# A change to a kernel

A Trainium2 kernel in raw Bass. Each change is traced through the code before it is run; then its result is given, and at the end why.

## The inputs

From the reference program:

~~~python
D_MODEL = 2048
BATCH = 1
SEQ = 512
DEPTH = 1
DEC_BATCH = 8
DEC_SEQ = 4
PAST_LEN = 2048
PAGE_SIZE = 128
N_HEADS = 8
HEAD_DIM = 128
ATTN_WIDTH = N_HEADS * HEAD_DIM
N_KV_HEADS = 2
GROUP = N_HEADS // N_KV_HEADS
KV_WIDTH = N_KV_HEADS * HEAD_DIM
IDX_HEADS = 16
IDX_DIM = 64
TOPK_MAX = 256
QBLOCK = 128
ROPE_THETA = 10000.0
CONV_WIDTH = D_MODEL - ATTN_WIDTH
CONV_KERNEL = 31
D_FF = -(-8 * D_MODEL // (3 * 256)) * 256
EPS = 1e-6
SPLIT_SIZES = (ATTN_WIDTH, KV_WIDTH, KV_WIDTH, IDX_HEADS * IDX_DIM, IDX_DIM, IDX_HEADS, 2 * CONV_WIDTH)
IN_WIDTH = sum(SPLIT_SIZES)
kernel_name = 'dsa_conformer_hybrid_step'
_gather_rows = jax.vmap(lambda rows, idx: rows[idx])
_drawn_inputs = setup_inputs
def setup_inputs(seed: int = 0) -> dict:
    key = jax.random.key(seed)
    ks = jax.random.split(key, 20)
    f32 = jnp.float32
    n_pages = PAST_LEN // PAGE_SIZE
    n_pool = (DEC_BATCH * n_pages * 5) // 4
    def nrm(k, shape, s):
        return jax.random.normal(k, shape, f32) * s
    page_table = jax.random.permutation(ks[6], n_pool)[:DEC_BATCH * n_pages].reshape(DEC_BATCH, n_pages).astype(jnp.int32)
    return {
        'x_prompt': nrm(ks[0], (BATCH, SEQ, D_MODEL), 1.0),
        'x_sample': nrm(ks[1], (DEC_BATCH, DEC_SEQ, D_MODEL), 1.0),
        'cache_k': nrm(ks[2], (DEPTH, n_pool, PAGE_SIZE, N_KV_HEADS, HEAD_DIM), 1.0),
        'cache_v': nrm(ks[3], (DEPTH, n_pool, PAGE_SIZE, N_KV_HEADS, HEAD_DIM), 1.0),
        'cache_idx_k': nrm(ks[4], (DEPTH, n_pool, PAGE_SIZE, IDX_DIM), 1.0),
        'state_conv': nrm(ks[5], (DEPTH, DEC_BATCH, CONV_KERNEL - 1, CONV_WIDTH), 0.5),
        'page_table': page_table,
        'norm_attn': 1.0 + nrm(ks[7], (DEPTH, D_MODEL), 0.05),
        'w_in': nrm(ks[8], (DEPTH, D_MODEL, IN_WIDTH), D_MODEL ** -0.5),
        'conv_dw': nrm(ks[9], (DEPTH, CONV_KERNEL, CONV_WIDTH), CONV_KERNEL ** -0.5),
        'conv_dw_bias': nrm(ks[10], (DEPTH, CONV_WIDTH), 0.02),
        'conv_ln_g': 1.0 + nrm(ks[11], (DEPTH, CONV_WIDTH), 0.05),
        'conv_ln_b': nrm(ks[12], (DEPTH, CONV_WIDTH), 0.02),
        'w_out': nrm(ks[13], (DEPTH, D_MODEL, D_MODEL), D_MODEL ** -0.5),
        'norm_ffn': 1.0 + nrm(ks[14], (DEPTH, D_MODEL), 0.05),
        'w_gate': nrm(ks[15], (DEPTH, D_MODEL, D_FF), D_MODEL ** -0.5),
        'w_up': nrm(ks[16], (DEPTH, D_MODEL, D_FF), D_MODEL ** -0.5),
        'w_down': nrm(ks[17], (DEPTH, D_FF, D_MODEL), D_FF ** -0.5),
        'norm_final': 1.0 + nrm(ks[18], (D_MODEL,), 0.05),
    }
def setup_inputs(seed=0):
    import zlib
    import numpy as np
    out = dict(_drawn_inputs(seed))
    spreads = {}
    factors = {'conv_dw_bias': 3.185, 'conv_ln_b': 6.484}
    for name, (base, spread) in spreads.items():
        noise = np.random.default_rng([zlib.crc32(name.encode()), seed]).standard_normal(out[name].shape)
        drawn = base * np.exp(spread * noise) if base else spread * noise
        out[name] = __import__('jax').numpy.asarray(drawn.astype(out[name].dtype))
    for name, factor in factors.items():
        out[name] = (out[name] * factor).astype(out[name].dtype)
    return out
~~~

## The kernel

This version passes the check below. Parts that the changes do not touch are left out, as marked.

~~~python
from contextlib import ExitStack, contextmanager
import numpy as np
import concourse.bass as bass
from concourse import mybir
F32 = mybir.dt.float32
F32R = mybir.dt.float32r
BF16 = mybir.dt.bfloat16
I32 = mybir.dt.int32
ALU = mybir.AluOpType
ACT = mybir.ActivationFunctionType
AX = mybir.AxisListType
P = 128
D = 2048
SEQ = 512
B, T = 8, 4
NS = B * T
NT = SEQ + NS
HALF = NT // 2
KT = D // P
NH, NKV, HD = 8, 2, 128
GRP = NH // NKV
IH, ID = 16, 64
PAST, PAGE = 2048, 128
NPG = PAST // PAGE
CW_, CK = 1024, 31
CT = CW_ // P
DFF = 5632
EPS = 1e-6
KP_, KS_ = min(256, SEQ // 4), min(256, (PAST + T) // 4)
INVALID, TAKEN, MASKED = -3.0e38, -3.3e38, -1.0e30
ISCALE = float(ID) ** -0.5 * float(IH) ** -0.5
ASCALE = float(HD) ** -0.5
# ... lines 33 to 39 stand in the diff
RING = 4
IB = 4
SLOTS, RSLOTS = 16, 12
SPP = 2
# ... lines 44 to 46 left out
P_QI = 0
P_U = P_QI + 4
P_Q = P_U + 8
P_K = P_Q + 4
P_V = P_K + 1
P_OUT = P_V + 1
P_FFN = P_OUT + KT // 2
P_CH = CJ + KT // 2
P_ALL = P_FFN + CH * P_CH
M_U, M_OUT, M_FFN, M_ALL = 2 * P_U + 1, 2 * P_OUT + 1, 2 * P_FFN + 1, 2 * P_ALL + 1
NCONST = 14
SEG = PAST // 4
SGW = SEG + NS
RB = 32
NB = SGW // RB
PAD = 16
NSK = PAST + NS
SW = [P * (i + 1) for i in range(4)]
SO = [0, 0, 256, 640]
BO = [0, 128, 384, 768]
# ... lines 67 to 70 left out
        self.fill = p + (2 + q) // RING + 1
        self.first = isinstance(p, int) and self.n < RING
class Chain:
    def __init__(self, eng, sem):
        self.eng, self.sem, self.n, self.reg = eng, sem, 0, 0
    def link(self, ins):
        ins.then_inc(self.sem, 1)
        self.n += 1
        self.eng.wait_ge(self.sem, self.n + self.reg)
# ... lines 80 to 87 left out
def build(nc, a, o):
    with ExitStack() as ctx:
        def sem(name):
            return ctx.enter_context(nc.semaphore(name))
        base = -(-nc.sbuf_base // 32) * 32
        ctx.enter_context(nc.sbuf_tensor("fence", [P, 53194], F32))
        def at(name, shape, dt, offset):
            return nc.alloc_sbuf_tensor_at(name, shape, dt, offset=base + offset)
# ... lines 96 to 101 left out
        ident = at("ident", [P, P], F32, C0)
# ... lines 103 to 107 left out
        S0 = C0 + 2816
# ... lines 109 to 112 left out
        biasP = at("biasP", [P, 1280], BF16, S0 + 31040)
# ... lines 114 to 118 left out
        kiT = at("kiT", [P, NT], F32, S0 + 47552)
        scP = at("scP", [P, 1152], F32, S0 + 49728)
        scS = at("scS", [P, SGW], F32, S0 + 54336)
# ... lines 122 to 129 left out
        R0 = S0 + 62656
# ... lines 131 to 135 left out
        rowselF = at("rowselF", [P, 2, P], F32, R0 + 24576)
        causF = at("causF", [P, P], F32, R0 + 25600)
# ... lines 138 to 140 left out
        vecA = at("vecA", [16, P], F32, S0 + 30208)
        cwN = at("cwN", [CK, CW_], F32, S0 + 26112)
        diag = at("diag", [P, 5, P], F32, S0 + 45376)
        idxN = at("idxN", [P, IB, NPG, ID], F32, R0)
# ... lines 145 to 150 stand in the diff
        hsel = at("hsel", [IH, P], F32, S0 + 30080)
        tsel = at("tsel", [P, NS], F32, S0 + 30592)
        tailm = at("tailm", [NS, NS], F32, S0 + 30720)
        rt = at("rt", [P, NT], F32, R0 + 23936)
        gbuf = at("gbuf", [P, SEQ + CK - 1 + B * (CK - 1 + T)], F32, R0)
        y = at("y", [P, CT, NT], F32, R0 + 3264)
        ga = at("ga", [P, NT], F32, R0 + 20672)
        sg = at("sg", [P, NT], F32, R0 + 22848)
        tg = at("tg", [P, P], F32, R0 + 26112)
        stN = at("stN", [120, 2, CW_], F32, S0)
        stT = at("stT", [P, CT, B * (CK - 1)], F32, S0 + 8192)
# ... lines 162 to 168 stand in the diff
        rl = at("rl", [P, NT], F32, S0 + 23936)
        sq = at("sq", [P, 2, NT], F32, S0 + 49728)
        pP = at("pP", [P, 3, SEQ], F32, S0 + 36672)
        pPT = at("pPT", [P, 2, 4, P], F32, S0 + 42816)
        ring_pages = at("ring_pages", [P, RSLOTS, 4, 256], F32, 0)
        own_pages = at("own_pages", [P, SLOTS - RSLOTS, 4, 256], F32, R0)
        late_pages = at("late_pages", [P, 4, 4, 256], F32, S0)
        kpT = [at("kpT0", [P, 2, NKV, 512], F32, R0 + 16384), at("kpT1", [P, 2, NKV, 512], F32, S0 + 54336)]
# ... lines 177 to 193 left out
        page = at("page", [P, B * NPG], I32, R0 + 27136)[64:65, :]
        m8 = at("m8", [P, 4, 8], F32, S0 + 36416)
        ps = ctx.enter_context(nc.psum_tensor("ps", [P, 8, 512], F32))
# ... lines 197 to 199 left out
        s_ev = sem("s_ev")
# ... lines 201 to 208 left out
        s_dve, s_pool = sem("s_dve"), sem("s_pool")
        s_wt, s_wtc = sem("s_wt"), sem("s_wtc")
        s_is, s_ir, s_ia = sem("s_is"), sem("s_ir"), sem("s_ia")
        s_caus = sem("s_caus")
        s_page = sem("s_page")
        s_ik = [sem(f"s_ik{i}") for i in range(IB)]
        s_iks = [sem(f"s_iks{i}") for i in range(IB)]
        s_it, s_ic = sem("s_it"), sem("s_ic")
        s_dt, s_dr, s_hs, s_xs = sem("s_dt"), sem("s_dr"), sem("s_hs"), sem("s_xs")
        s_st, s_stt, s_stc = sem("s_st"), sem("s_stt"), sem("s_stc")
        s_sg, s_conv, s_tg, s_tt, s_co = sem("s_sg"), sem("s_conv"), sem("s_tg"), sem("s_tt"), sem("s_co")
        s_tap, s_add = sem("s_tap"), sem("s_add")
        s_smul, s_ssum = sem("s_smul"), sem("s_ssum")
        s_topk = sem("s_topk")
        s_bias = sem("s_bias")
# ... lines 224 to 256 left out
        ic = a["cache_idx_k"][0]
        NPOOL = ic.shape[0]
        block = ctx.enter_context(nc.Block())
        def halves(ap):
            return ap.rearrange("p (h n) -> p h n", h=2)
# ... lines 262 to 270 left out
        def pv_bank(kv):
            rows = ps[:, (4, 7)[kv], 0:P].rearrange("p (b v g t) -> p b v g t", b=4, v=NKV, g=GRP)
            return rows[:, :, kv, :, :].rearrange("p b g t -> p g b t")
        def mixed(x, kv, g):
            c0 = SEQ + 4 * T * g
            return x[:, GRP * kv:GRP * kv + GRP, c0:c0 + 4 * T].rearrange("p g (b t) -> p g b t", b=4)
        def rows_out(eng, dst, src, last, width, sem_done):
            eng.copy(dst[:, 0:4, :], src.rearrange("p (i d) -> p i d", i=4))
            eng.copy(dst[0:NS, 4, :], last).then_inc(sem_done, 1)
# ... lines 280 to 292 stand in the diff
            s = n % SLOTS if n < 48 else n - 44
            return ring_pages[:, s, :, :] if s < RSLOTS else own_pages[:, s - RSLOTS, :, :]
        def turned_keys(q, kv):
# ... lines 296 to 298 left out
        def page_numbers(eng, g, k0, k1):
            at0 = [64 * g + NPG * (m % 4) + 4 * (m // 4) for m in range(16)]
            return [[eng.value_load(page[0:1, p + k:p + k + 1], min_val=0, max_val=NPOOL - 1) for k in range(k0, k1)]
                    for p in at0]
        def page_chunks(eng, k0, k1, landed, late):
            eng.wait_ge(s_page, 16)
            numbers = page_numbers(eng, 0, k0, k1)
            eng.wait_ge(s_mm, 2 * M_OUT)
            for n in list(range(48)) + list(range(60, 64)) + list(range(48, 60)):
                g, v = n // 32, n // 16 % 2
                if n == 32:
                    numbers = page_numbers(eng, 1, k0, k1)
                if n == RSLOTS:
                    eng.wait_ge(s_mix, CT)
                if SLOTS <= n < 48:
                    eng.wait_ge(s_chunk, 2 * (n - SLOTS + 1))
                elif 48 <= n < 60:
                    eng.wait_ge(s_chunk, 2 * (n - 12 + 1))
                for k in range(k0, k1):
                    eng.dma_start(page_slot(n)[:, k, :],
                                  (kc, vc)[v][bass.ds(numbers[n % 16][k - k0], 1), :, :].rearrange("a s d -> (a s) d")
                                  ).then_inc(landed[n % SLOTS] if n < 60 else late, 16)
        @block.sync
        def _(sp):
            def load(u, src, k=UK, cols=P):
                if not u.first:
                    sp.wait_ge(s_lo, u.n - RING + 1)
                sp.dma_start(raw[:, u.slot, 0:k, 0:cols], src).then_inc(s_raw[u.slot], 16)
            def col(w, c, hf):
                return w[:, UK * hf:UK * hf + UK, bass.ds(c, P)]
            sp.dma_start(ident[:, :], a["c_ident"]).then_inc(s_vec, 16)
            sp.dma_start(vecA[:, :], a["norm_attn"][0].rearrange("(k p) -> k p", p=P)).then_inc(s_vec, 16)
            for i in range(5):
                sp.dma_start(xN[i][0:tok[i], :], x_rows[i]).then_inc(s_xn[i], 16)
            sp.wait_ge(s_xn[3], 16)
# ... lines 334 to 338 left out
            with sp.Fori(1, 4) as i:
                for q in range(4):
                    load(Unit(P_QI + i, q), col(w_in, COL_QI + 256 * i + P * (q // 2), q % 2))
            def conv_input(i):
                for q in range(4):
# ... lines 344 to 351 stand in the diff
                for q in range(4):
                    load(Unit(P_Q + i, q), col(w_in, COL_Q + 256 * i + P * (q // 2), q % 2))
            for q in range(8):
                load(Unit(P_K, q), col(w_in, COL_K + P * (q // 2), q % 2))
            page_chunks(sp, 0, SPP, s_pg, s_late)
            def residual(i, s):
                sp.dma_start(xTr[:, s, :], xT_dram[:, bass.ds(2 * i + s, 1), :].rearrange("p a n -> p (a n)")
                             ).then_inc(s_xr[s], 16)
            sp.wait_ge(s_chunk, 2 * 36)
            for q in range(4):
                load(Unit(P_OUT, q), col(w_out, P * (q // 2), (1 - q, q % 2)[q // 2]))
            sp.wait_ge(s_sp[0], 32)
            sp.wait_ge(s_sp[1], 32)
            sp.wait_ge(s_gl, 4)
            for s in range(2):
                residual(0, s)
            with sp.Fori(1, 8) as i:
                for q in range(4):
                    load(Unit(P_OUT + i, q), col(w_out, 256 * i + P * (q // 2), q % 2))
                    if q % 2:
                        sp.wait_ge(s_ev, M_OUT + 2 * i + q // 2 - 1)
                        residual(i, q // 2)
            sp.dma_start(gfN[:, :], a["norm_final"].rearrange("(k p) -> k p", p=P)).then_inc(s_gf, 16)
# ... lines 375 to 385 left out
            for i in range(5):
                dst = o["y_prompt"][0][P * i:P * i + P, :] if i < 4 else o["y_sample"].rearrange("b t d -> (b t) d")
                for half, done, n in ((0, s_ya, 2 * i + 4), (1, s_yd, 2 * i + 2)):
                    sp.wait_ge(done, n)
                    sp.dma_start(dst[:, D // 2 * half:D // 2 * half + D // 2],
                                 yo[0:tok[i], i, D // 2 * half:D // 2 * half + D // 2]).then_inc(s_yo, 16)
            sp.wait_ge(s_yo, 160)
            sp.wait_ge(s_kio, 32)
            sp.wait_ge(s_cvo, 48)
            sp.wait_ge(s_ko, 32)
            sp.wait_ge(s_vo, 32)
        @block.gpsimd
        def _(pool):
# ... lines 399 to 403 left out
            pool.dma_start(page, a["page_table"].rearrange("(o b) n -> o (b n)", o=1)).then_inc(s_page, 16)
            nc.gpsimd.memset(ones[:, :], 1.0).then_inc(s_pool, 1)
            nc.gpsimd.memset(qpad[:, :, :, :], 0.0).then_inc(s_pool, 1)
            nc.gpsimd.memset(stat[:, :], EPS).then_inc(s_pool, 1)
# ... lines 408 to 413 left out
                pool.wait_ge(s_xe, 5 * (kb + 1))
                pool.dma_start(xT_dram[:, 4 * kb:4 * kb + 4, :], xT[:, kb % 2, :, :]).then_inc(s_sp[kb % 2], 16)
            pool.wait_ge(s_xl, 20)
# ... lines 417 to 433 stand in the diff
            pool.wait_ge(s_wtc, 2)
            pool.dma_start(stN[:, :, :], a["state_conv"][0].rearrange("(a b) s c -> (b s) a c", a=2)).then_inc(s_st, 16)
            pool.dma_start(o["conv_sample"][0][:, 0:CK - 1 - T, :], a["state_conv"][0][:, T:CK - 1, :]
# ... lines 437 to 441 left out
            def tap_sums(c, a0, a1):
                for k in range(max(a0, 1), a1):
                    n = (NA - 1) * c + k
# ... lines 445 to 451 stand in the diff
                    pool.wait_ge(s_ssum, 2 * c)
                for t in range(T):
                    nc.gpsimd.tensor_tensor(tapS[:, :, t, :], gs[:, :, t:t + CK], cw[:, bass.ds(c, 1), :].to_broadcast(
                        [P, B, CK]), ALU.mult).then_inc(s_smul, 1)
            pool.wait_ge(s_lo, 4 * P_U + 6)
            for q in range(4):
                low(Unit(P_U, 4 + q))
# ... lines 459 to 467 left out
            pool.wait_ge(s_co, CT)
# ... lines 469 to 471 left out
            def lows(p):
# ... lines 473 to 480 left out
            for c in range(CT):
                nc.gpsimd.tensor_tensor(y[:, c, :], y[:, c, :], rl[:, :], ALU.mult).then_inc(s_yn, 1)
# ... lines 483 to 492 left out
        def _(act):
# ... lines 494 to 504 left out
            act.wait_ge(s_pool, 3)
            act.wait_ge(s_ct, 1)
            nc.scalar.copy(vec[:, 0:16], ps[:, 0, 0:16]).then_inc(s_cc, 1)
# ... lines 508 to 534 left out
            nc.scalar.copy(vec[:, 16:56], ps[:, 4, 0:40]).then_inc(s_cc, 1)
            nc.scalar.copy(cw[:, :, :], ps[:, 5, 0:CT * CK].rearrange("p (c k) -> p c k", c=CT)).then_inc(s_cc, 1)
            for q in range(4, 6):
                hi(Unit(-1, 2 + q))
            def hi4(p):
                for q in range(4):
# ... lines 541 to 546 stand in the diff
                    act.wait_ge(s_is, n + 1)
                    if n >= 2:
                        act.wait_ge(s_ia, n - 1)
                    nc.scalar.activation(rel[:, n % 2, 0:SW[i]], ps[:, 4 + n % 4, 0:SW[i]], ACT.Relu).then_inc(s_ir, 1)
                    n += 1
            act.wait_ge(s_nt, 1)
            act.wait_ge(s_xl, 20)
# ... lines 554 to 576 stand in the diff
            def state_rows(c):
                act.wait_ge(s_tt, c + 1)
                nc.scalar.copy(cout[:, bass.ds(c * P, P)], ps[0:CK - 1 + NS, 6, 0:P]).then_inc(s_co, 1)
            def tap_products(c, a0, a1):
                for k in range(a0, a1):
                    if k >= 3:
                        act.wait_ge(s_add, (NA - 1) * c + k - 2)
# ... lines 584 to 590 stand in the diff
                act.wait_ge(s_tg, i)
                if not (isinstance(i, int) and i == 1):
                    act.wait_ge(s_conv, CN * (i - 1))
                for q in range(4):
                    tap_products(i - 1, NA * q // 4, NA * (q + 1) // 4)
                    hi(Unit(P_U + i, 4 + q))
            def conv_step(i):
                conv_highs(i)
                sigmoid_gate(M_U + 2 * i + 1)
# ... lines 600 to 625 left out
            act.wait_ge(s_ysl, CT)
            act.wait_ge(s_mm, 2 * M_OUT)
            for c in range(CT):
                nc.scalar.copy(xhi[:, 8 + c, :], y[:, c, :]).then_inc(s_yh, 1)
# ... lines 630 to 760 left out
        def _(dve):
            ve = nc.vector
            ch = Chain(dve, s_dve)
# ... lines 764 to 767 left out
            def x_low(n):
                kb, i = divmod(n, 5)
                dve.wait_ge(s_xh, n + 1)
                dst = (slice(None), slice(4 * kb, 4 * kb + 4), slice(P * i, P * i + tok[i]))
# ... lines 772 to 823 left out
            def rope(dst, slot, m, before, cos, sin, width):
# ... lines 825 to 827 left out
                for p0 in range(0, P, r):
                    q0 = p0 + r if p0 // r % 2 == 0 else p0 - r
                    ins = ve.tensor_tensor(rt2[p0:p0 + r], acc(slot, q0, q0 + r), sin[p0:p0 + r], ALU.mult)
                ins.then_inc(s_ev, 1)
                dve.wait_ge(s_ev, m + 1)
                ve.tensor_tensor(dst, dst, rt2, ALU.add).then_inc(s_proj, 1)
            def pair(p, first, second, mid=None, lows=True):
                if lows:
                    lo(Unit(p, 4))
                    lo(Unit(p, 5))
                dve.wait_ge(s_mm, 4 * p + 4)
                first()
                if mid:
                    mid()
                if lows:
                    lo(Unit(p, 6))
                    lo(Unit(p, 7))
                dve.wait_ge(s_mm, 4 * p + 6)
                second()
# ... lines 847 to 854 left out
            ve.tensor_scalar(wiP[:, :, :], ps[:, 7, 0:64].rearrange("p (i h) -> p i h", i=4), ISCALE, None, ALU.mult
                             ).then_inc(s_wtc, 1)
            dve.wait_ge(s_wtc, 1)
            n = 0
            for i in range(1, 4):
                for hh in range(IH):
                    dve.wait_ge(s_ir, n + 1)
                    dst = scP[:, SO[i]:SO[i] + SW[i]]
                    if hh == 0:
                        ve.tensor_scalar(dst, rel[:, n % 2, 0:SW[i]], wiP[:, i, 0:1], None, ALU.mult).then_inc(s_ia, 1)
                    else:
                        dve.wait_ge(s_ia, n)
                        ve.scalar_tensor_tensor(dst, rel[:, n % 2, 0:SW[i]], wiP[:, i, hh:hh + 1], dst,
# ... lines 868 to 879 stand in the diff
                r = slice(64 * par, 64 * par + 64)
                for b in range(B):
                    last = ve.scalar_tensor_tensor(wsel[r, b, par, T * b:T * b + T], ps[r, 7, T * b:T * b + T],
                                                   ISCALE, tsel[r, T * b:T * b + T], ALU.mult, ALU.mult)
            last.then_inc(s_wtc, 1)
# ... lines 885 to 892 stand in the diff
                for i in range(1, 4):
# ... lines 894 to 912 stand in the diff
            def taps(c, k0, k1):
                for k in range(k0, k1):
                    wk = cw[:, bass.ds(c, 1), k]
                    if k == 0:
                        ve.tensor_scalar(even_taps, gbuf[:, 0:SEQ], wk, vec[:, bass.ds(32 + c, 1)], ALU.mult, ALU.add
                                         ).then_inc(s_conv, 1)
                    elif k == 1:
                        ve.tensor_scalar(odd_taps, gbuf[:, 1:1 + SEQ], wk, None, ALU.mult).then_inc(s_conv, 1)
                    else:
                        dst = odd_taps if k % 2 else even_taps
                        dve.wait_ge(s_conv, CN * c + k - 1)
                        ve.scalar_tensor_tensor(dst, gbuf[:, k:k + SEQ], wk, dst, ALU.mult, ALU.add
                                                ).then_inc(s_conv, 1)
            def convolved(c):
                taps(c, ND // 2, ND)
                ys = y[:, bass.ds(c, 1), SEQ:NT].rearrange("p a n -> p (a n)")
                dve.wait_ge(s_smul, T * c + T)
                ve.reduce_sum(ys, tapS[:, :, :, :].rearrange("p b t k -> p (b t) k"), AX.X).then_inc(s_ssum, 1)
                dve.wait_ge(s_ssum, 2 * c + 1)
                ve.tensor_scalar(ys, ys, vec[:, bass.ds(32 + c, 1)], None, ALU.add).then_inc(s_ssum, 1)
                yp = y[:, bass.ds(c, 1), 0:SEQ].rearrange("p a n -> p (a n)")
                dve.wait_ge(s_conv, CN * c + ND)
                dve.wait_ge(s_add, (NA - 1) * c + NA - 1)
                ve.tensor_tensor(yp, odd_taps, y2[:, :], ALU.add).then_inc(s_conv, 1)
                dve.wait_ge(s_conv, CN * c + ND + 1)
                ve.tensor_tensor(yp, even_taps, yp, ALU.add).then_inc(s_conv, 1)
            def gated(c):
                if not (isinstance(c, int) and c == 0):
                    dve.wait_ge(s_conv, CN * c)
                ve.tensor_copy(gs[:, :, 0:CK - 1], stT[:, bass.ds(c, 1), :].rearrange("p a (b s) -> p (a b) s", b=B))
                dve.wait_ge(s_sg, c + 1)
                ve.tensor_tensor(gbuf[:, CK - 1:CK - 1 + SEQ], ga[:, 0:SEQ], sg[:, 0:SEQ], ALU.mult)
                ch.link(ve.tensor_tensor(gs[:, :, CK - 1:], ga[:, SEQ:].rearrange("p (b t) -> p b t", b=B),
                                         sg[:, SEQ:].rearrange("p (b t) -> p b t", b=B), ALU.mult))
                if not (isinstance(c, int) and c == 0):
                    dve.wait_ge(s_tt, c)
                ve.tensor_copy(tg[:, 0:CK - 1], gbuf[:, SEQ:SEQ + CK - 1])
                ve.tensor_copy(tg[:, CK - 1:CK - 1 + NS].rearrange("p (b t) -> p b t", b=B), gs[:, :, CK - 1:]).then_inc(s_tg, 1)
            def plain(dst, slot):
                ve.tensor_tensor(dst, acc(slot), rs2, ALU.mult).then_inc(s_ev, 1)
            def topk_sample(first, rounds):
                with dve.Fori(0, rounds) as r:
                    topk_round(first + r)
            def topk_round(r):
                ve.max(m8[:, 0, :], scS[:, :]).then_inc(s_topk, 1)
                dve.wait_ge(s_topk, T0 + 2 * r + 1)
                ve.tensor_copy(tops[:, bass.ds(8 * r, 8)], m8[:, 0, :])
                ve.match_replace(scS[:, :], m8[:, 0, :], scS[:, :], TAKEN).then_inc(s_topk, 1)
                topk_waits(T0 + 2 * r + 2)
            def pair_lists():
                for s in range(1, 4):
                    last = ve.tensor_copy(lists[:, s - 1, :], tops[NS * s:NS * s + NS, :])
# ... lines 965 to 975 left out
            def cut_value():
# ... lines 977 to 980 left out
                for s in range(1, 4):
                    last = ve.tensor_copy(vn[NS * s:NS * s + NS, 0:1], vn[0:NS, 0:1])
# ... lines 983 to 989 left out
            def running_counts(k):
                d = 1 << k
                src, dst = cum[k % 2], cum[1 - k % 2]
                ch.link(ve.tensor_tensor(dst[:, :, PAD:], src[:, :, PAD:], src[:, :, PAD - d:PAD + RB - d], ALU.add))
            def block_counts():
                ch.link(ve.tensor_copy(blk[:, 0, PAD:], cum[1][:, :, PAD + RB - 1]))
                for k in range(5):
                    d = 1 << k
                    src, dst = blk[:, k % 2, :], blk[:, 1 - k % 2, :]
                    ch.link(ve.tensor_tensor(dst[:, PAD:], src[:, PAD:], src[:, PAD - d:PAD + NB - d], ALU.add))
            def segment_needs():
                for s in range(3):
                    last = ve.tensor_copy(sel4[:, s:s + 1], blk[NS * s:NS * s + NS, 1, PAD + NB - 1:PAD + NB])
# ... lines 1003 to 1005 left out
                for s in range(4):
                    last = ve.tensor_copy(vn[NS * s:NS * s + NS, 1:2], need4[:, s:s + 1])
                ch.link(last)
            def chosen_bias():
                rank, mark = cum[1][:, :, PAD:], cum[0][:, :, PAD:]
                keys = scK[:, :].rearrange("p (b n) -> p b n", b=NB)
                ch.link(ve.tensor_tensor(rank, rank, blk[:, 1, PAD - 1:PAD - 1 + NB].unsqueeze(2).to_broadcast([P, NB, RB]),
                                         ALU.add))
                ch.link(ve.tensor_scalar(rank, rank, vn[:, 1:2], None, ALU.is_le))
                ch.link(ve.scalar_tensor_tensor(mark, keys, vn[:, 0:1], rank, ALU.is_equal, ALU.mult))
                ch.link(ve.scalar_tensor_tensor(rank, keys, vn[:, 0:1], mark, ALU.is_gt, ALU.max))
# ... lines 1017 to 1038 stand in the diff
            topk_sample(R1, 4)
            R1 += 4
            rope_pair(P_Q + 1, qT, 2, 11, c1, s1, HD, lows=False)
            topk_sample(R1, 2)
            R1 += 2
            dve.wait_ge(s_sums, 2)
            ve.tensor_scalar(halves(mu[:, :]), ps[:, 6:8, 0:HALF], 1.0 / CW_, None, ALU.mult).then_inc(s_mu, 1)
# ... lines 1046 to 1054 stand in the diff
                pair_lists()
                sort_lists(128)
            def first_counts():
                equal_marks()
# ... lines 1059 to 1063 left out
            rope_pair(P_Q + 3, qT, 6, 15, c1, s1, HD, mid=join_lists, lows=False)
# ... lines 1065 to 1076 left out
            for kv in range(NKV):
                last = ve.tensor_copy(
                    qpad[:, :, kv, 16 * kv:16 * kv + 16].rearrange("p b (g t) -> p g b t", g=GRP),
                    qT[:, GRP * kv:GRP * kv + GRP, SEQ:NT].rearrange("p g (b t) -> p g b t", b=B))
            last.then_inc(s_qp, 1)
            for x in range(32 + 4):
                if x < 32:
# ... lines 1084 to 1090 left out
                    ve.tensor_scalar(stat[:, 24 + x % 4:25 + x % 4], stat[:, 36 + x % 4:37 + x % 4], -ASCALE, None,
                                     ALU.mult).then_inc(s_nm, 1)
# ... lines 1093 to 1164 left out
            def ffn_dve(c, last):
# ... lines 1166 to 1179 left out
                def add(j, s):
# ... lines 1181 to 1212 left out
        def _(pe):
# ... lines 1214 to 1232 left out
            def pair(p):
                tile(p, 0)
                tile(p, 1)
            pe.wait_ge(s_vec, 16 * 2)
            te.transpose(ps[:, 0, 0:16], vecA[:, :], ident[0:16, 0:16]).then_inc(s_ct, 1)
# ... lines 1238 to 1251 left out
            for kb in range(4):
# ... lines 1253 to 1258 left out
                if kb == 2:
                    pe.wait_ge(s_pool, 1)
# ... lines 1261 to 1267 left out
                    te.transpose(ps[:, 4, 0:40], vecN[:, :], ident[0:40, 0:40])
                    for c in range(CT):
                        ins = te.transpose(ps[:, 5, CK * c:CK * c + CK], cwN[:, P * c:P * c + P], ident[0:CK, 0:CK])
                    ins.then_inc(s_ct, 1)
            tile(P_QI, 1)
            with pe.Fori(1, 4) as i:
                pair(P_QI + i)
            pe.wait_ge(s_proj, 1)
# ... lines 1276 to 1281 stand in the diff
            for i in range(1, 4):
                for hh in range(IH):
                    if n >= 4:
                        pe.wait_ge(s_ir, n - 3)
                    p0 = 64 * (hh % 2)
                    te.matmul(ps[:, 4 + n % 4, 0:SW[i]], qT[p0:p0 + 64, hh // 2, P * i:P * i + P],
                              kiT[p0:p0 + 64, 0:SW[i]], start=True, stop=True).then_inc(s_is, 1)
                    n += 1
            pe.wait_ge(s_ir, 3 * IH)
            for i in range(4):
                te.transpose(ps[:, 4, ID * i:ID * i + ID], kiT[0:64, P * i:P * i + P], ident[0:64, 0:64])
# ... lines 1293 to 1344 stand in the diff
            def new_state(c):
                pe.wait_ge(s_tg, c + 1)
                if not (isinstance(c, int) and c == 0):
                    pe.wait_ge(s_co, c)
                te.transpose(ps[:, 6, 0:P], tg[:, :], ident[:, :]).then_inc(s_tt, 1)
            pair(P_U)
            with pe.Fori(1, CT) as i:
                tile(P_U + i, 0)
# ... lines 1353 to 1358 left out
            pe.wait_ge(s_conv, CN * CT)
            pe.wait_ge(s_ssum, 2 * CT)
            pe.wait_ge(s_co, CT)
# ... lines 1362 to 1367 left out
            for c in range(CT):
# ... lines 1369 to 1372 left out
                ins.then_inc(s_sqm, 1) if c < CT - 1 else ins.then_inc(s_sums, 1)
# ... lines 1374 to 1438 left out
            for g in range(2):
# ... lines 1440 to 1442 left out
                for c in range(5):
                    w = SEG if c < 4 else NS
                    r0, c0 = NS * min(c, 3), SEG * (c // 4)
# ... lines 1446 to 1474 left out
                for c in range(4):
# ... lines 1476 to 1485 left out
                    for k in range(4):
                        for b in range(4):
                            ins = te.matmul(ps[32 * b:32 * b + 32, 7, 0:256], pST[:, 4 * c + k, 32 * b:32 * b + 32],
                                            page_slot(n0 + b)[:, k, :], start=(c == 0 and k == 0), stop=False,
                                            skip_group_check=True)
# ... lines 1491 to 1568 left out
def constants():
# ... lines 1570 to 1572 left out
    for n, width in ((0, HD), (2, ID)):
        half = width // 2
# ... lines 1575 to 1606 left out
~~~

## The check

Each version is built for the chip and then run in the instruction-level simulator with its race detector on. The run must end, and the outputs must be finite and agree with the reference within bounds. A version can fail by a data race, a semaphore race, a deadlock, NaN or inf, wrong values, a read of memory that it has not written, or a refusal by the build. The simulator fills memory that was never written with NaN and refuses most reads of bytes that still belong to an earlier tile.

## Change 1, to the kernel above

~~~diff
--- before.py
+++ after.py
@@ -33,7 +33,7 @@
 COL_Q, COL_K, COL_V, COL_QI, COL_KI = 0, 1024, 1280, 1536, 2560
 COL_U = COL_KI + ID + IH
 KIW = ID + IH
-EARLY = 12
+FIRST = 11
 NA = 10
 ND = CK - NA
 CN = ND + 2
@@ -145,6 +145,8 @@
         idxT = at("idxT", [P, 2, NPG // 2, P], F32, R0 + 16384)
         kiN = at("kiN", [P, 5, ID], F32, R0 + 24576)
         rel = at("rel", [P, 2, 512], F32, S0 + 17408)
+        relI = [rel, at("rel1", [P, 2, 512], F32, S0 + 54336)]
+        relT = at("relT", [64, B, NS], F32, R0 + 25856)
         wT = at("wT", [IH, NT], F32, S0 + 21760)
         qiS = at("qiS", [P, B, 2, IH, T], F32, S0 + 23936)
         wsel = at("wsel", [P, B, 2, NS], F32, S0 + 28032)
@@ -162,7 +164,7 @@
         cout = at("cout", [CK - 1 + NS, CW_], F32, S0 + 26880)
         tapS = at("tapS", [P, B, T, CK], F32, S0 + 17408)
         y2 = at("y2", [P, SEQ], F32, S0 + 21760)
-        tap = at("tap", [P, 2, SEQ], F32, S0 + 49728)
+        tap = [at("tap0", [P, SEQ], F32, S0 + 47552), at("tap1", [P, SEQ], F32, S0 + 59712)]
         vT = at("vT", [P, NKV, NT], F32, S0 + 49728)
         kN = at("kN", [P, 5, 256], F32, S0 + 38848)
         mu = at("mu", [P, NT], F32, S0 + 21760)
@@ -280,13 +282,21 @@
         def store_rows(eng, prompt, sample, src, sem_done):
             eng.dma_start(prompt.rearrange("(i p) d -> p i d", p=P), src[:, 0:4, :]).then_inc(sem_done, 16)
             eng.dma_start(sample, src[0:NS, 4, :]).then_inc(sem_done, 16)
-        def index_pages(eng, b, g0, g1, landed):
-            if b >= IB:
-                eng.wait_ge(s_it, 2 * (b - IB + 1))
-            with eng.Fori(g0, g1) as g:
+        def index_pages(eng, b, landed):
+            with eng.Fori(0, NPG) as g:
                 pg = eng.value_load(page[0:1, bass.ds(b * NPG + g, 1)], min_val=0, max_val=NPOOL - 1)
                 eng.dma_start(idxN[:, b % IB, bass.ds(g, 1), :].rearrange("p a d -> p (a d)"),
                               ic[bass.ds(pg, 1), :, :].rearrange("a s d -> (a s) d")).then_inc(landed[b % IB], 16)
+        def index_numbers(eng, g0):
+            return [[eng.value_load(page[0:1, b * NPG + g:b * NPG + g + 1], min_val=0, max_val=NPOOL - 1)
+                     for g in range(g0, g0 + NPG // 2)] for b in range(IB, B)]
+        def late_index_pages(eng, numbers, g0, landed):
+            for b in range(IB, B):
+                eng.wait_ge(s_it, 2 * (b - IB + 1))
+                for g in range(NPG // 2):
+                    eng.dma_start(idxN[:, b % IB, g0 + g, :],
+                                  ic[bass.ds(numbers[b - IB][g], 1), :, :].rearrange("a s d -> (a s) d")
+                                  ).then_inc(landed[b % IB], 16)
         def page_slot(n):
             if n >= 60:
                 return late_pages[:, n - 60, :, :]
@@ -344,8 +354,8 @@
                     load(Unit(P_U + i, q), col(w_in, COL_U + P * i + CW_ * (q // 2), q % 2))
             conv_input(0)
             sp.wait_ge(s_page, 16)
-            for b in range(IB, B):
-                index_pages(sp, b, NPG // 2, NPG, s_iks)
+            numbers = index_numbers(sp, NPG // 2)
+            late_index_pages(sp, numbers, NPG // 2, s_iks)
             with sp.Fori(1, 8) as i:
                 conv_input(i)
             with sp.Fori(0, 4) as i:
@@ -417,17 +427,20 @@
             pool.wait_ge(s_ssq, 5)
             pool.wait_ge(s_caus, 1)
             pool.wait_ge(s_ct, 2)
+            nc.gpsimd.memset(wsel[:, :, :, :], 0.0).then_inc(s_pool, 1)
+            nc.gpsimd.memset(qiS[:, :, :, :, :], 0.0).then_inc(s_pool, 1)
             for dst, name in ((hsel, "c_hsel"), (tsel, "c_tsel"), (tailm, "c_tail")):
                 pool.dma_start(dst[:, :], a[name]).then_inc(s_const, 16)
             pool.wait_ge(s_page, 16)
-            for b in range(B):
-                index_pages(pool, b, 0, NPG if b < IB else NPG // 2, s_ik)
-                if b == IB - 1:
-                    pool.wait_ge(s_ia, 3 * IH)
-                    for i in range(1, 4):
-                        v = scP[:, SO[i] + SW[i] - P:SO[i] + SW[i]]
-                        nc.gpsimd.affine_select(out=v, in_=v, compare_op=ALU.is_ge, fill=INVALID, base=0,
-                                                pattern=[[-1, P]], channel_multiplier=1).then_inc(s_pool, 1)
+            for b in range(IB):
+                index_pages(pool, b, s_ik)
+            numbers = index_numbers(pool, 0)
+            pool.wait_ge(s_ia, 3 * IH)
+            for i in range(1, 4):
+                v = scP[:, SO[i] + SW[i] - P:SO[i] + SW[i]]
+                nc.gpsimd.affine_select(out=v, in_=v, compare_op=ALU.is_ge, fill=INVALID, base=0,
+                                        pattern=[[-1, P]], channel_multiplier=1).then_inc(s_pool, 1)
+            late_index_pages(pool, numbers, 0, s_ik)
             pool.wait_ge(s_nc, 1)
             store_rows(pool, o["idx_k_prompt"][0, 0], o["idx_k_sample"][0].rearrange("b t d -> (b t) d"), kiN, s_kio)
             pool.wait_ge(s_is, 3 * IH)
@@ -445,7 +458,7 @@
                     pool.wait_ge(s_tap, NA * c + k + 1)
                     if k >= 2:
                         pool.wait_ge(s_add, n - 1)
-                    nc.gpsimd.tensor_tensor(y2[:, :], y2[:, :], tap[:, (k - 1) % 2, :], ALU.add).then_inc(s_add, 1)
+                    nc.gpsimd.tensor_tensor(y2[:, :], y2[:, :], tap[(k - 1) % 2][:, :], ALU.add).then_inc(s_add, 1)
             def sampled_products(c):
                 pool.wait_ge(s_tg, c + 1)
                 if not (isinstance(c, int) and c == 0):
@@ -541,6 +554,19 @@
                     hi(Unit(p, 4 + q))
             with act.Fori(0, 4) as i:
                 hi4(P_QI + i)
+            def keys_turned(b, g):
+                act.wait_ge(s_it, 2 * b + g + 1)
+                if b >= 2:
+                    act.wait_ge(s_dt, 2 * (b - 1) + 1)
+                nc.scalar.copy(idxT[:, b % 2, 4 * g:4 * g + 4, :], ps[:, g, :].rearrange("p (k n) -> p k n", k=4)
+                               ).then_inc(s_ic, 1)
+            def relu_scores(b, c):
+                act.wait_ge(s_dt, 2 * b + c + 2)
+                if b >= 2:
+                    act.wait_ge(s_hs, 2 * (b - 1) + 1)
+                nc.scalar.activation(relI[b % 2][:, c, :], ps[:, (2, 6)[b % 2] + c, :], ACT.Relu).then_inc(s_dr, 1)
+            for g in range(2):
+                keys_turned(0, g)
             n = 0
             for i in range(1, 4):
                 for hh in range(IH):
@@ -554,23 +580,17 @@
             act.wait_ge(s_proj, 9)
             rows_out(nc.scalar, kiN, ps[:, 4, 0:4 * ID], ps[0:NS, 5, 0:ID], ID, s_nc)
             act.wait_ge(s_ia, 3 * IH)
+            act.wait_ge(s_dt, 1)
+            nc.scalar.activation(relT[:, :, :], ps[0:64, 6, 0:B * NS].rearrange("p (b n) -> p b n", b=B), ACT.Relu
+                                 ).then_inc(s_dr, 1)
             for b in range(B):
-                for g in range(2):
-                    act.wait_ge(s_it, 2 * b + g + 1)
-                    if b >= 2:
-                        act.wait_ge(s_dt, 3 * (b - 1))
-                    nc.scalar.copy(idxT[:, b % 2, 4 * g:4 * g + 4, :], ps[:, 5, :].rearrange("p (k n) -> p k n", k=4)
-                                   ).then_inc(s_ic, 1)
-                for c in range(3):
-                    n = 3 * b + c
-                    r, w = (P, 512) if c < 2 else (P // 2, NS)
-                    act.wait_ge(s_dt, n + 1)
-                    if n >= 2:
-                        act.wait_ge(s_hs, n - 1)
-                    nc.scalar.activation(rel[0:r, n % 2, 0:w], ps[0:r, 6 + n % 2, 0:w], ACT.Relu).then_inc(s_dr, 1)
+                for c in range(2):
+                    if b < B - 1:
+                        keys_turned(b + 1, c)
+                    relu_scores(b, c)
             for c in range(CT):
                 act.wait_ge(s_stt, c + 1)
-                nc.scalar.copy(stT[:, c, :], ps[:, 4 + c % 4, 0:240]).then_inc(s_stc, 1)
+                nc.scalar.copy(stT[:, c, :], ps[:, (6, 7, 0, 1)[c % 4], 0:240]).then_inc(s_stc, 1)
             def sigmoid_gate(m):
                 act.wait_ge(s_ev, m + 1)
                 nc.scalar.activation(sg[:, :], sg[:, :], ACT.Sigmoid).then_inc(s_sg, 1)
@@ -584,7 +604,7 @@
                     if k == 0:
                         dst = y2[:, :]
                     else:
-                        dst = tap[:, (k - 1) % 2, :]
+                        dst = tap[(k - 1) % 2][:, :]
                     nc.scalar.activation(dst, gbuf[:, ND + k:ND + k + SEQ], ACT.Copy,
                                          scale=cw[:, bass.ds(c, 1), ND + k]).then_inc(s_tap, 1)
             def conv_highs(i):
@@ -868,12 +888,12 @@
                                                 ALU.mult, ALU.add).then_inc(s_ia, 1)
                     n += 1
             dve.wait_ge(s_proj, 9)
-            ve.memset(wsel[:, :, :, :], 0.0)
-            ch.link(ve.memset(qiS[:, :, :, :, :], 0.0))
+            dve.wait_ge(s_pool, 5)
             for half in range(2):
                 for src in range(2):
-                    ve.tensor_copy(qiS[64 * half:64 * half + 64, :, half, src::2, :].rearrange("p b j t -> p j b t"),
+                    last = ve.tensor_copy(qiS[64 * half:64 * half + 64, :, half, src::2, :].rearrange("p b j t -> p j b t"),
                                    qT[64 * src:64 * src + 64, :, SEQ:NT].rearrange("p j (b t) -> p j b t", t=T))
+            last.then_inc(s_wtc, 1)
             dve.wait_ge(s_wt, 2)
             dve.wait_ge(s_const, 16 * NCONST)
             for par in range(2):
@@ -885,8 +905,7 @@
             def topk_waits(count):
                 dve.wait_ge(s_topk, count)
                 ve.tensor_copy(stat[:, 61:62], stat[:, 60:61])
-            dve.wait_ge(s_pool, 6)
-            with dve.Fori(0, KP_ // 8) as r:
+            def prompt_round(r):
                 for i in range(1, 4):
                     ve.max(m8[:, i, :], scP[:, SO[i]:SO[i] + SW[i]]).then_inc(s_topk, 1)
                 topk_waits(6 * r + 3)
@@ -894,19 +913,23 @@
                     v = scP[:, SO[i]:SO[i] + SW[i]]
                     ve.match_replace(v, m8[:, i, :], v, TAKEN).then_inc(s_topk, 1)
                 topk_waits(6 * r + 6)
-            for i in range(1, 4):
-                last = ve.tensor_scalar(biasP[:, BO[i]:BO[i] + SW[i]], scP[:, SO[i]:SO[i] + SW[i]],
-                                        0.5 * (INVALID + TAKEN), MASKED, ALU.is_gt, ALU.mult)
-            last.then_inc(s_bias, 1)
-            dve.wait_ge(s_hs, 3 * B)
+            def prompt_bias():
+                for i in range(1, 4):
+                    last = ve.tensor_scalar(biasP[:, BO[i]:BO[i] + SW[i]], scP[:, SO[i]:SO[i] + SW[i]],
+                                            0.5 * (INVALID + TAKEN), MASKED, ALU.is_gt, ALU.mult)
+                last.then_inc(s_bias, 1)
+            dve.wait_ge(s_pool, 8)
+            with dve.Fori(0, FIRST) as r:
+                prompt_round(r)
+            dve.wait_ge(s_hs, 2 * B + 1)
             ve.memset(scS[0:3 * NS, SEG:SGW], INVALID)
             for s in range(4):
                 rows = scS[NS * s:NS * s + NS, 0:SEG].rearrange("p (k r n) -> p k r n", r=2, n=P)
                 for par in range(2):
-                    ve.tensor_copy(rows[:, :, par, :],
-                                   ps[NS * par:NS * par + NS, s // 2, 256 * (s % 2):256 * (s % 2) + 256].rearrange(
-                                       "p (k n) -> p k n", k=2))
-            ch.link(ve.tensor_tensor(scS[3 * NS:P, SEG:SGW], ps[0:NS, 4, 0:NS], tailm[:, :], ALU.add))
+                    r0 = 2 * NS * (s // 2) + NS * par
+                    ve.tensor_copy(rows[:, :, par, :], ps[r0:r0 + NS, 4, 256 * (s % 2):256 * (s % 2) + 256].rearrange(
+                        "p (k n) -> p k n", k=2))
+            ch.link(ve.tensor_tensor(scS[3 * NS:P, SEG:SGW], ps[0:NS, 5, 0:NS], tailm[:, :], ALU.add))
             ch.link(ve.tensor_copy(scK[:, :], scS[:, :]))
             ve.memset(gbuf[:, 0:CK - 1], 0.0).then_inc(s_xs, 1)
             even_taps, odd_taps = ps[:, 4, 0:SEQ], ps[:, 5, 0:SEQ]
@@ -1017,22 +1040,28 @@
                 dve.wait_ge(s_cvo, 48)
                 ve.tensor_scalar(biasS[:, :].rearrange("p (b n) -> p b n", b=NB), rank, 0.5, MASKED, ALU.is_lt, ALU.mult
                                  ).then_inc(s_bias, 1)
-            def u_step(c, conv):
+            T0 = 6 * (KP_ // 8)
+            def u_step(c):
                 pair(P_U + c, lambda: plain(halves(ga[:, :]), 0), lambda: plain(halves(sg[:, :]), 1),
-                     mid=(lambda: taps(c - 1, 0, ND // 2)) if conv else None, lows=False)
-                if conv:
-                    convolved(c - 1)
+                     mid=lambda: taps(c - 1, 0, ND // 2), lows=False)
+                convolved(c - 1)
                 gated(c)
-                topk_round(EARLY + c)
-            T0 = 6 * (KP_ // 8)
-            topk_sample(0, EARLY)
+                for k in range(2):
+                    topk_round(2 * c - 2 + k)
+            def prompt_rounds(r0, r1):
+                for r in range(r0, r1):
+                    prompt_round(r)
             dve.wait_ge(s_stc, CT)
             dve.wait_ge(s_kio, 32)
             ch.link(ve.memset(tg[:, :], 0.0))
-            u_step(0, False)
+            pair(P_U, lambda: plain(halves(ga[:, :]), 0), lambda: plain(halves(sg[:, :]), 1),
+                 mid=lambda: prompt_rounds(FIRST, FIRST + 2), lows=False)
+            gated(0)
+            prompt_rounds(FIRST + 2, KP_ // 8)
+            prompt_bias()
             with ch.loop(1, CT, 1) as c:
-                u_step(c, True)
-            R1 = EARLY + CT
+                u_step(c)
+            R1 = 2 * CT - 2
             dve.wait_ge(s_tg, CT)
             rope_pair(P_Q, qT, 0, 9, c1, s1, HD, mid=lambda: taps(CT - 1, 0, ND // 2), lows=False)
             convolved(CT - 1)
@@ -1046,9 +1075,7 @@
             topk_sample(R1, 2)
             R1 += 2
             rope_pair(P_Q + 2, qT, 4, 13, c1, s1, HD, lows=False)
-            topk_sample(R1, 4)
-            R1 += 4
-            assert R1 == KS_ // 8
+            topk_sample(R1, KS_ // 8 - R1)
             dve.wait_ge(s_sqrt, 2)
             ve.reciprocal(rl[:, :], rl[:, :]).then_inc(s_rl, 1)
             def join_lists():
@@ -1276,6 +1303,21 @@
             for i in range(4):
                 ins = te.transpose(ps[:, 7, IH * i:IH * i + IH], wT[:, P * i:P * i + P], ident[0:IH, 0:IH])
             ins.then_inc(s_wt, 1)
+            def turn(b, g):
+                if g == 0:
+                    pe.wait_ge(s_ik[b % IB], 16 * (NPG if b < IB else NPG + NPG // 2))
+                    if b >= IB:
+                        pe.wait_ge(s_iks[b % IB], 16 * (NPG // 2))
+                if b:
+                    pe.wait_ge(s_ic, 2 * (b - 1) + g + 1)
+                for k in range(4):
+                    q = 8 * g + 2 * k
+                    ins = te.transpose(ps[:, g, P * k:P * k + P],
+                                       idxN[:, b % IB, q:q + 2, :].rearrange("p a d -> p (a d)"), ident[:, :])
+                ins.then_inc(s_it, 1)
+            pe.wait_ge(s_ev, M_U - 1)
+            for g in range(2):
+                turn(0, g)
             pe.wait_ge(s_proj, 9)
             pe.wait_ge(s_wtc, 1)
             n = 0
@@ -1293,52 +1335,47 @@
             te.transpose(ps[0:NS, 5, 0:ID], kiT[0:64, SEQ:NT], ident[0:64, 0:64]).then_inc(s_nt, 1)
             pe.wait_ge(s_const, 16 * NCONST)
             te.matmul(ps[:, 7, 0:NS], hsel[:, :], wT[:, SEQ:NT], start=True, stop=True).then_inc(s_wt, 1)
+            def scores(b, c):
+                pe.wait_ge(s_ic, 2 * b + c + 1)
+                if b:
+                    pe.wait_ge(s_dr, (2 * (b - 2) + c + 2) if b >= 2 else 1)
+                te.matmul(ps[:, (2, 6)[b % 2] + c, :], qiS[:, b, :, :, :].rearrange("p r h t -> p (r h t)"),
+                          idxT[:, b % 2, 4 * c:4 * c + 4, :].rearrange("p k n -> p (k n)"),
+                          start=True, stop=True).then_inc(s_dt, 1)
+            def head_sums(b):
+                pe.wait_ge(s_dr, 2 * b + 3)
+                for c in range(2):
+                    te.matmul(ps[64 * c:64 * c + 64, 4, :], wsel[:, b, :, :].rearrange("p r n -> p (r n)"),
+                              relI[b % 2][:, c, :], start=(b == 0), stop=(b == B - 1), skip_group_check=True
+                              ).then_inc(s_hs, 1)
             pe.wait_ge(s_nc, 1)
             pe.wait_ge(s_ev, M_U)
             pe.wait_ge(s_wtc, 2)
-            def head_sum(n):
-                b, c = divmod(n, 3)
-                pe.wait_ge(s_dr, n + 1)
-                if c < 2:
-                    te.matmul(ps[0:2 * NS, c, :], wsel[:, b, :, :].rearrange("p r n -> p (r n)"), rel[:, n % 2, :],
-                              start=(b == 0), stop=(b == B - 1)).then_inc(s_hs, 1)
+            for b in range(B):
+                ins = te.matmul(ps[0:64, 6, NS * b:NS * b + NS], qiS[0:64, b, 0, :, :].rearrange("p h t -> p (h t)"),
+                                kiT[0:64, SEQ:NT], start=True, stop=True)
+            ins.then_inc(s_dt, 1)
+            for b in range(B):
+                for c in range(2):
+                    if b < B - 1:
+                        turn(b + 1, c)
+                    scores(b, c)
+                if b == 0:
+                    pe.wait_ge(s_wtc, 3)
+                    pe.wait_ge(s_dr, 1)
+                    for t in range(B):
+                        ins = te.matmul(ps[0:NS, 5, 0:NS], wsel[0:64, t, 0, :], relT[:, t, :], start=(t == 0),
+                                        stop=(t == B - 1))
+                    ins.then_inc(s_hs, 1)
                 else:
-                    te.matmul(ps[0:NS, 4, 0:NS], wsel[0:64, b, 0, :], rel[0:64, n % 2, 0:NS],
-                              start=(b == 0), stop=(b == B - 1)).then_inc(s_hs, 1)
-            for b in range(B):
-                pe.wait_ge(s_ik[b % IB], 16 * (NPG if b < IB else NPG + NPG // 2))
-                if b >= IB:
-                    pe.wait_ge(s_iks[b % IB], 16 * (NPG // 2))
-                for g in range(2):
-                    if b or g:
-                        pe.wait_ge(s_ic, 2 * b + g)
-                    for k in range(4):
-                        q = 8 * g + 2 * k
-                        ins = te.transpose(ps[:, 5, P * k:P * k + P],
-                                           idxN[:, b % IB, q:q + 2, :].rearrange("p a d -> p (a d)"), ident[:, :])
-                    ins.then_inc(s_it, 1)
-                pe.wait_ge(s_ic, 2 * b + 2)
-                for c in range(3):
-                    n = 3 * b + c
-                    if n >= 2:
-                        pe.wait_ge(s_dr, n - 1)
-                    if c < 2:
-                        te.matmul(ps[:, 6 + n % 2, :], qiS[:, b, :, :, :].rearrange("p r h t -> p (r h t)"),
-                                  idxT[:, b % 2, 4 * c:4 * c + 4, :].rearrange("p k n -> p (k n)"),
-                                  start=True, stop=True).then_inc(s_dt, 1)
-                    else:
-                        te.matmul(ps[0:64, 6 + n % 2, 0:NS], qiS[0:64, b, 0, :, :].rearrange("p h t -> p (h t)"),
-                                  kiT[0:64, SEQ:NT], start=True, stop=True).then_inc(s_dt, 1)
-                    if n >= 1:
-                        head_sum(n - 1)
-            head_sum(3 * B - 1)
+                    head_sums(b - 1)
+            head_sums(B - 1)
             pe.wait_ge(s_st, 16)
-            pe.wait_ge(s_xs, 1)
             for c in range(CT):
                 if c >= 4:
                     pe.wait_ge(s_stc, c - 3)
                 for half in range(2):
-                    ins = te.transpose(ps[:, 4 + c % 4, 120 * half:120 * half + 120], stN[:, half, P * c:P * c + P],
+                    ins = te.transpose(ps[:, (6, 7, 0, 1)[c % 4], 120 * half:120 * half + 120], stN[:, half, P * c:P * c + P],
                                        ident[0:120, 0:120])
                 ins.then_inc(s_stt, 1)
             pe.wait_ge(s_stc, CT)
~~~

### Trace

1. Hunks in order.
- `EARLY` becomes `FIRST = 11`.
- `relI` adds rel1 at S0+54336 (4096 B), and `relT` is added at R0+25856 (1024 B).
- `tap` splits into S0+47552 and S0+59712 (2048 B each).
- The index page loader splits into an early and a late form, on SP and Pool.
- Pool memsets `wsel` and `qiS`, and takes `affine_select` out of the loop, still ahead of the late loads.
- Act gets `keys_turned`, `relu_scores` and the relT activation. stT turns use banks 6,7,0,1.
- DVE drops its memsets, waits `s_pool` 5 and 8, adds an `s_wtc` increment, splits the prompt rounds and reads scores from banks 4 and 5.
- DVE reschedules the sample rounds. PE is rewritten around `turn`, `scores` and `head_sums`, and drops its `s_xs` wait.

2. Top-k counts. KP_ = 128 gives 16 prompt rounds: 0..10 in the Fori, 11 and 12 in `mid`, 13..15 after `gated(0)`. The waits 6r+3 and 6r+6 reach 96 = T0. Sample rounds are 2c-2+k: c=1 gives 0,1 and c=7 gives 12,13. R1 = 14, then 4+2+2 makes 22, then 32-22 = 10. All 32 are run, and the T0+2r+2 waits are continuous.

3. Does moving `prompt_bias` later leave `scP` exposed? It spans S0+49728..54336. The old `tap` lay there, but the new buffers are 47552..49600 and 59712..61760. The printed `sq` and `vT` aliases belong to later phases. tap0 covers kiT (47552..49728). Act writes tap0 only after `s_tg`, which follows `s_hs` 17, and the last kiT reads precede the PE sums counted there. The list of tensors around S0+58688..62656 is left out. The late `kpT1` reaches S0+62528, so the area is at least scratch by attention time.

4. `s_pool`: 3 early increments, two memsets make 5, three selects make 8. DVE's waits for 5 and 8 match. wsel is 28032..30080 and qiS is 23936..28032. Both meet cwN (26112..30208) at the early time. Pool has passed `s_ct` 2, which the cwN transposes raise, so those reads are done. Earlier tensors in the left-out lines cannot be checked here.

5. `s_wtc` now goes wiP 1, qiS 2, wsel 3. Is Pool's `pool.wait_ge(s_wtc, 2)` before the stN load still enough? stN overwrites the first 8192 B of S0. The printed use it must trail is the qT copy, and that is exactly count 2; index matmuls are covered by `s_is` 48. PE waits 2 before using qiS, and 3 before its first wsel matmul. Closed.

6. Early turn. `turn(0, g)` writes banks 0 and 1 after `s_ev >= M_U-1 = 8`. If tiles alternate two accumulator slots of two banks, the ninth evacuation (m=8) reads slot 1 and banks 0,1 are free. `acc` is left out, but the stats view and the later M_U wait before banks 2,3 fit this. `keys_turned(0, g)` writes idxT[0], R0+16384..20480. `rt` starts at R0+23936, clear of it, and of idxT overlaps only idxT[1], which is written after `s_proj` 9. Lines 131 to 135 are left out, so another resident cannot be excluded or asserted.

7. Index loads. Pool issues b=0..3 in full before it waits `s_ia` 48, so `s_ik[0]` reaches 256 and PE's early turn can run. Act then copies, and the prompt relu loop goes on; there is no cycle. Late b=4 waits `s_it` 2, i.e. turn(0) finished; b=7 waits 8. Counts for b=4: 16*24 on `s_ik[0]` and 128 on `s_iks[0]`, from 8 pages each. The b=0 wait has passed before any late increment is issued. Each late loader holds 32 page values; `page_numbers` on SP makes 16*2 = 32 too.

8. PE/Act loop. relT matmuls raise `s_dt` to 1, scores(0,0) to 2, scores(0,1) to 3.
- keys_turned(2,g) waits `s_dt` 3, so scores(0) has finished with idxT[0].
- turn(2,0) waits `s_ic` 3, the read of bank 0 by keys_turned(1,0).
- scores(2,0) waits `s_dr` 2, relu(0,0) out of bank 2.
- relu(2,0) waits `s_hs` 3: the tail sum plus head_sums(0). PE issues these before b=2 begins.
- Last trip: b=7 makes no turn; scores(7,1) waits `s_ic` 16; head_sums(7) waits `s_dr` 17 = 1+16. `s_hs` ends at 1+16 = 17, DVE's `2 * B + 1`.
No wait needs a later instruction.

9. Bank conflicts. relT matmuls use bank 6, whose prompt reads ended by `s_ir` 48. scores(1,0) reuses bank 6 after `s_dr` 1. Bank 7 holds the hsel product that DVE reads until `s_wtc` 3; scores(1,1) comes after PE's wait for 3 in the b=0 branch. Bank 5 was read by `rows_out`, closed by `s_nc`; the same wait covers bank 4.

10. Accumulation. `head_sums` writes ps[0:64] and ps[64:128] of bank 4, both with start at b=0. The Trainium skill's PSUM page says a first-matmul clear covers the bank only on the 32-partition quadrants written, so the c=1 clear leaves quadrants 0,1 alone. Output start 64 is a legal column tile. The tail sum has bank 5 to itself.

11. Reads of the sums. r0 = 64*(s//2)+32*par: s=3, par=1 gives partition 96, the second chunk, odd rows, columns 256..511. This matches the old bank s//2. The tail reads bank 5. Values agree.

12. rel1 covers scS (54336..56512). DVE writes scS after `s_hs` 17, after every rel1 read. relT (25856..26880) meets `rt` (to 26112), `causF` (to 26112) and `tg` (26112..26624). Rope ended by `s_proj` 9. Pool's `s_caus` wait precedes its `s_pool` 5, on which DVE's qiS increment and then PE's relT matmuls depend. `tg` is memset after `s_stc`. kiN ends at 25856 exactly.

13. State transposes. Is the dropped `s_xs` wait needed? DVE still reads banks 4,5 there, but the transposes now use 6,7,0,1. relu(7) is closed by `s_dr` 17, turns in 0,1 by `s_ic` 16. c>=4 waits `s_stc` c-3. pair(P_U) and new_state follow `s_stc` CT. The gbuf memset follows `s_hs` 17, so idxN is dead.

14. No printed line yields a fault. The riskiest access is the early keys_turned(0) and its banks 0,1, closed on the printed side by `pe.wait_ge(s_ev, M_U - 1)` and the distance to `rt`. What remains is an unseen alias at R0+16384, S0+23936 or S0+59712, which could show as a data race or a refused read. The forecast is a pass.

Verdict before the run: it passes the check (chance of passing: 76 in 100).

### Result

The version passed the check. It also gave the right result on a Trainium2 chip.

## Why change 1 passed

A near version failed with a data race:

~~~text
RaceCondition: Single-core race (core 0)
WRITE(relT_103) without proper synchronization with prior op READ(relT_103) which is PE instruction #1044, but this WRITE is only synchronized with PE instructions through #1033.
Prior Instruction I-8186 :  PE Matmult wait:S[s_wtc]>=3 out=[dt.float32@ps_set+2560:[[4096, 32], [1, 32]]] in=[dt.float32@relT_103_set:[[256, 64], [1, 32]], dt.float32@wsel_106_set:[[512, 64], [1, 32]]] start_tensor_calc=True stop_tensor_calc=False tile_size=(64, 32) tile_position=(0, 0) 
[cut]
~~~

From that version to this one:

~~~diff
--- before.py
+++ after.py
@@ -165,5 +165,5 @@
         tapS = at("tapS", [P, B, T, CK], F32, S0 + 17408)
         y2 = at("y2", [P, SEQ], F32, S0 + 21760)
-        tap = at("tap", [P, 2, SEQ], F32, S0 + 49728)
+        tap = [at("tap0", [P, SEQ], F32, S0 + 47552), at("tap1", [P, SEQ], F32, S0 + 59712)]
         vT = at("vT", [P, NKV, NT], F32, S0 + 49728)
         kN = at("kN", [P, 5, 256], F32, S0 + 38848)
@@ -459,5 +459,5 @@
                     if k >= 2:
                         pool.wait_ge(s_add, n - 1)
-                    nc.gpsimd.tensor_tensor(y2[:, :], y2[:, :], tap[:, (k - 1) % 2, :], ALU.add).then_inc(s_add, 1)
+                    nc.gpsimd.tensor_tensor(y2[:, :], y2[:, :], tap[(k - 1) % 2][:, :], ALU.add).then_inc(s_add, 1)
             def sampled_products(c):
                 pool.wait_ge(s_tg, c + 1)
@@ -605,5 +605,5 @@
                         dst = y2[:, :]
                     else:
-                        dst = tap[:, (k - 1) % 2, :]
+                        dst = tap[(k - 1) % 2][:, :]
                     nc.scalar.activation(dst, gbuf[:, ND + k:ND + k + SEQ], ACT.Copy,
                                          scale=cw[:, bass.ds(c, 1), ND + k]).then_inc(s_tap, 1)
@@ -1363,4 +1363,5 @@
                 if b == 0:
                     pe.wait_ge(s_wtc, 3)
+                    pe.wait_ge(s_dr, 1)
                     for t in range(B):
                         ins = te.matmul(ps[0:NS, 5, 0:NS], wsel[0:64, t, 0, :], relT[:, t, :], start=(t == 0),
~~~

The place most easily broken is the first read of `relT` by PE. Act fills it once with the Relu of bank 6 and increments `s_dr`. PE reads it in the b=0 branch, in the tail sum `relT[:, t, :]`.

The other waits on the way there do not cover that write. `turn(1, c)` and `scores(0, c)` wait for `s_ic` 1 and 2, and `keys_turned(0, g)` raised both before Act reached relT. `scores(0, c)` skips its `s_dr` wait because of `if b:`. `pe.wait_ge(s_wtc, 3)` orders PE only after the DVE selector products in `wsel`. Only `pe.wait_ge(s_dr, 1)` orders the tail matmuls after Act's write.

The near version differs here by exactly that line; its other differing lines move `tap` off `scP`, which this message does not concern. Its message names a PE Matmult with `wait:S[s_wtc]>=3` that reads `relT_103` and `wsel_106` into `ps_set+2560`, which is bank 5. The WRITE is Act's Relu, the only writer of relT, a tensor that this change adds: it was synchronized with PE only through #1033, while the read is #1044. PE could therefore sum the tail scores before they were written.

The deciding rule, from the code and the message, is that a consumer must be ordered after its producer, for example by a wait on the producer's own increment or by a chain of waits that starts from it.

The trace in hindsight. The forecast was right. Steps 8, 9 and 10 carried most of it: the loop counts, the banks and the accumulation recount correctly, including `s_hs` 17 and `s_dr` 17.

The decisive read was not closed. Step 9 used `s_dr` 1 only for bank 6 in `scores(1,0)`, step 12 checked relT's aliases, and no step quoted `pe.wait_ge(s_dr, 1)` before the tail sum. Step 14 ranked the early `keys_turned(0)` as riskiest instead.

Step 6 rested on a guess at `acc`'s slots. Steps 3, 4 and 6 left unseen aliases open, and step 5 took the use that `s_wtc` 2 protects from qT, whose address is left out. The clean run settles these doubts for this version.

To carry over. When one product is moved out of a loop into its own buffer, check that its first consumer is ordered after the producer, for example by a wait on the producer's own semaphore, or on a chain of waits that starts from it; the wait for the other operand here, and waits for copies issued before the producer, do not order that read.
